# A change to a kernel

A Trainium2 kernel in raw Bass. Each change is traced through the code before it is run; then its result is given, and at the end why.

## The inputs

From the reference program:

~~~python
D_MODEL = 1024
BATCH = 1
SEQ = 512
DEPTH = 1
N_ATT_HEADS = 8
HEAD_DIM = 64
ATT_WIDTH = N_ATT_HEADS * HEAD_DIM
Q_BLOCK = 128
CONV_WIDTH = 512
CONV_K = 3
N_GROUPS = 4
EXPERTS_PER_GROUP = 4
N_EXPERTS = N_GROUPS * EXPERTS_PER_GROUP
TOP_K_IN_GROUP = 2
D_EXPERT = 256
PLE_DIM = 256
EPS = 1e-6
NEG_INF = -1e30
PROJ_SIZES = (ATT_WIDTH, ATT_WIDTH, ATT_WIDTH, N_ATT_HEADS,
              CONV_WIDTH, CONV_WIDTH, CONV_WIDTH, D_MODEL, D_MODEL)
PROJ_WIDTH = 3 * ATT_WIDTH + N_ATT_HEADS + 3 * CONV_WIDTH + 2 * D_MODEL
GRID_W = 64
CTX_LEN = 256
RET_HEADS = 8
RET_QK_DIM = 64
RET_V_DIM = 128
RET_QK_WIDTH = RET_HEADS * RET_QK_DIM
RET_V_WIDTH = RET_HEADS * RET_V_DIM
CHUNK = 128
ROPE_BASE = 10000.0
FOURIER_GROUPS = 4
FOURIER_GROUP_DIM = 128
FOURIER_WIDTH = FOURIER_GROUPS * FOURIER_GROUP_DIM
Q_OFF = 0
K_OFF = Q_OFF + RET_QK_WIDTH
V_OFF = K_OFF + RET_QK_WIDTH
G_OFF = V_OFF + RET_V_WIDTH
F_OFF = G_OFF + RET_V_WIDTH
IN_COLS = F_OFF + FOURIER_WIDTH
def setup_inputs(seed=0):
    out = dict(first_inputs(seed))
    for name, value in second_inputs(seed + 1).items():
        if name != "x":
            out[name + "_2"] = value
    return out
def setup_inputs(seed=0):
    import zlib
    import numpy as np
    out = dict(_drawn_inputs(seed))
    spreads = {}
    factors = {'q_norm_g': 4.123,
     'k_norm_g': 5.447,
     'b_rg': 6.3,
     'b_re': 7.76,
     'ple_norm_g': 6.836,
     'b_mod_2': 6.312,
     'norm1_w_2': 6.115,
     'b_branch_gate_2': 39.984,
     'norm2_w_2': 4.328,
     'conv_b_2': 8.0}
    for name, (base, spread) in spreads.items():
        noise = np.random.default_rng([zlib.crc32(name.encode()), seed]).standard_normal(out[name].shape)
        drawn = base * np.exp(spread * noise) if base else spread * noise
        out[name] = __import__('jax').numpy.asarray(drawn.astype(out[name].dtype))
    for name, factor in factors.items():
        out[name] = (out[name] * factor).astype(out[name].dtype)
    return out
~~~

## The kernel

This version passes the check below. Parts that the changes do not touch are left out, as marked.

~~~python
from contextlib import ExitStack
import numpy as np
import concourse.bass as bass
from concourse import mybir
F32 = mybir.dt.float32
F32R = mybir.dt.float32r
I32 = mybir.dt.int32
ALU = mybir.AluOpType
ACT = mybir.ActivationFunctionType
AX = mybir.AxisListType
P = 128
T = 512
D = 1024
KC = D // P
NT = T // P
# ... lines 16 to 24 left out
GROUPS, PER_GROUP = 4, 4
EXPERTS = GROUPS * PER_GROUP
ROUTE = GROUPS + EXPERTS
# ... lines 28 to 53 left out
N_ATT, N_MOE, N_PLE, N_RET, N_FFN, N_OUT = range(6)
# ... lines 55 to 60 left out
TOP = 2
PAIRS = TOP * T
EXTRA = PAIRS // P - 1
SLOTS = EXPERTS + EXTRA
STEPS = SLOTS
UNITS = 3 * STEPS
NOWHERE = 4096
RC_U = 0
RC_PLACE = RC_U + P
RC_TIE = RC_PLACE + P
RC_CODE = RC_TIE + 16
RC_LEVEL = RC_CODE + 2 * TOP * NT
RC_FULL = RC_LEVEL + 3
RC_HOME = RC_FULL + 3
RC_OWN = RC_HOME + EXPERTS
RC_SLOT = RC_OWN + EXPERTS
RC_AWAY = RC_SLOT + SLOTS
RC_UPTO = RC_AWAY + 2 * SLOTS
RC_COLS = RC_UPTO + EXTRA
def shape_constants():
# ... lines 81 to 102 left out
    four, expert = np.arange(4), np.arange(EXPERTS)
# ... lines 104 to 106 left out
    tail = np.concatenate([P * np.arange(1, 4), P * np.arange(1, 4), EXPERTS - 1 - expert, expert, np.arange(SLOTS),
                           np.full(2 * SLOTS, NOWHERE / P), np.arange(EXTRA)])
# ... lines 109 to 122 left out
def build(nc, a, const, out):
    scratch_c = nc.dram_tensor("scratch_c", [HEADS, T], F32, kind="Internal").ap()
    h_rows = nc.dram_tensor("h_rows", [T, D], F32, kind="Internal").ap()
    y_rows = nc.dram_tensor("y_rows", [PAIRS, D], F32, kind="Internal").ap()
    scratch_x = nc.dram_tensor("scratch_x", [P, KC * T], F32, kind="Internal").ap()
    root = ExitStack()
    with root:
# ... lines 130 to 219 left out
        with ExitStack() as s:
            hot = buffers(s)("hot", [P, TOP * NT, P])
# ... lines 222 to 229 left out
        at_row = sb("at_row", [P, 2, SLOTS], I32)
        last_row = sb("last_row", [P, 1])
        comb_s = sb("comb_s", [P, SLOTS])
        pl = sb("pl", [P, KC, T])
        with ExitStack() as s:
            sb = buffers(s)
            ctx_x = sb("ctx_x", [P, KC, CTX])
            ctx_sq = sb("ctx_sq", [P, KC, CTX])
            sig = sb("sig", [P, 2, T])
            ctx_pre = sb("ctx_pre", [P, 2, CTX])
            ctx_r = sb("ctx_r", [P, CTX])
        with ExitStack() as s:
            sb = buffers(s)
            y_sb = sb("y_sb", [P, D])
            act_u = sb("act_u", [P, 2, 2 * P])
# ... lines 245 to 250 stand in the diff
            h32 = buffers(s)("h32", [P, KC, T])
        with ExitStack() as s:
            y_back = buffers(s)("y_back", [P, TOP, NT, D])
        raw_more = [sb(f"raw_more{j}", [P, 16, P]) for j in range(2)]
        hg = [sb(f"hg{j}", [P, D]) for j in range(2)]
        wr_raw = sb("wr_raw", [P, KC, ROUTE])
        rc = sb("rc", [P, RC_COLS])
        b_route = sb("b_route", [P, ROUTE])
        rt = sb("rt", [P, NT, ROUTE])
        versus = sb("versus", [P, NT * 5, 4, 4])
        beaten = sb("beaten", [P, NT, ROUTE])
        g_mask = sb("g_mask", [P, NT, GROUPS])
        g_exp = sb("g_exp", [P, NT, GROUPS])
        chosen = sb("chosen", [P, NT, EXPERTS])
        choice = sb("choice", [P, TOP, NT, EXPERTS])
        picked = sb("picked", [P, TOP, NT, EXPERTS])
        value = sb("value", [P, TOP, NT])
        home = sb("home", [P, TOP, NT])
        place = sb("place", [P, TOP, NT])
        slot_of = sb("slot_of", [P, TOP, NT])
        comb = sb("comb", [P, TOP, NT])
# ... lines 272 to 274 left out
        over = sb("over", [P, EXPERTS, 3])
        extra = sb("extra", [P, 1 + EXPERTS])
        ahead = sb("ahead", [P, EXPERTS])
        beyond = sb("beyond", [P, EXPERTS])
        past = sb("past", [P, TOP * NT, 3])
        tiles = sb("tiles", [P, TOP * NT])
        in_slot = sb("in_slot", [P, TOP * NT, SLOTS])
        coded = sb("coded", [P, TOP * NT, 2, SLOTS])
        passed = sb("passed", [P, EXTRA, EXPERTS - 1])
# ... lines 284 to 316 left out
            step = sb("step", [P, 2, 4])
# ... lines 318 to 333 left out
        psum = root.enter_context(nc.psum_tensor("psum", [P, 8, T], F32))
        G = semaphores(
# ... lines 336 to 342 left out
            "pre_ready", "h_hi_ready", "h_lo_ready",
# ... lines 344 to 378 left out
        def half_slot(pe, j, half, tile_of, bank, chunks=KC, between=None):
# ... lines 380 to 399 left out
        def add_square(dve, r, c, norms=None):
# ... lines 401 to 405 left out
            else:
                dve.wait_ge(G["ss_added"], 8 * (r - 1) + c)
                dve.tensor_tensor(ss[:, :], ss[:, :], sq[:, c % 2, :], ALU.add).then_inc(G["ss_added"], 1)
# ... lines 409 to 422 left out
        def norm_hi(act, n, shift=None, between=None):
            for c in range(KC):
# ... lines 425 to 429 left out
                ins.then_inc(G["h_hi_ready"], 1)
# ... lines 431 to 437 left out
        def norm_lo(dve, n, c, shift=None):
            dve.wait_ge(G["h_hi_ready"], 8 * n + c + 1)
# ... lines 440 to 442 left out
            else:
                ins = dve.scalar_tensor_tensor(out=h_lo[:, c, :], in0=pre[:, c % 2, :], scalar=shift(c),
                                               in1=hi, op0=ALU.add, op1=ALU.subtract)
# ... lines 446 to 453 left out
        S = semaphores("x_in0", "x_in1", "v_in", "small_in", "x_turned", "v_copied", "x_sq", "x_diag")
# ... lines 455 to 520 left out
        def start_vector(dve):
            dve.memset(eps[:, :], EPS).then_inc(H["t_y"], 1)
            dve.memset(u_zero, 0.0).then_inc(M["m_y_lo"], 1)
            dve.memset(ones[:, :], 1.0).then_inc(W["wm_free"], 2)
            dve.memset(silu_c[:, 0:4, :], 0.0).then_inc(W["wm_mod"], 1)
            dve.memset(silu_c[:, 4:8, :], 0.0).then_inc(W["wm_silu"], 1)
# ... lines 527 to 571 left out
        def forget_scalar(act):
# ... lines 573 to 582 left out
            act.wait_ge(W["wm_mod"], 1)
            act.wait_ge(W["wm_silu"], 1)
            act.wait_ge(S["v_copied"], 1)
            for v in range(2):
                act.activation(silu_c[:, :, v:v + 1], vec[:, V_C + 8 * v:V_C + 8 * v + 8]
                               .rearrange("p (k o) -> p k o", o=1), ACT.Silu).then_inc(W["wm_silu"], 1)
        def forget_vector(dve):
# ... lines 590 to 596 left out
            dve.tensor_tensor_scan(c_row[:, :], f_one, f_z, 0.0, ALU.mult, ALU.add).then_inc(FG["c_row"], 1)
# ... lines 598 to 607 left out
        W = semaphores("wm_silu", "wm_in0", "wm_in1", "wm_free", "wm_mod")
        def mod_load(sp, m, k):
            sp.wait_ge(W["wm_free"], 8 * m + k - 7)
            sp.dma_start(wm_raw[:, k % 2, :], a["w_mod_2"][k * P:(k + 1) * P, bass.ds(4 * T * m - 4 * T, 4 * T)])\
              .then_inc(W[f"wm_in{k % 2}"], 16)
        def mod_product(pe, m, k):
            if k == 0:
                pe.wait_ge(W["wm_silu"], 3)
                pe.wait_ge(W["wm_mod"], 3 * m - 2)
            pe.wait_ge(W[f"wm_in{k % 2}"], 64 * m + 16 * (k // 2) - 48)
# ... lines 618 to 620 left out
            done.then_inc(W["wm_free"], 1)
        def mod_copy(act, m):
            act.wait_ge(W["wm_free"], 8 * m + 2)
            act.wait_ge(M["m_qk"], 2 * m + 1)
            act.activation(mod_row[:, :], psum[:, MODS, :], ACT.Copy).then_inc(W["wm_mod"], 1)
        def mod_turn(pe, m):
            pe.wait_ge(W["wm_mod"], 3 * m - 1)
            for b in range(4):
                done = pe.transpose(psum[:, MODS, b * P:(b + 1) * P], mod_row[:, b * P:(b + 1) * P], ident)
            done.then_inc(W["wm_mod"], 1)
        def mod_bias(dve, m):
            dve.wait_ge(W["wm_mod"], 3 * m)
            block = psum[:, MODS, :].rearrange("p (b i w) -> p i b w", b=4, i=4)
            for v in range(2):
                done = dve.tensor_tensor(mod[:, bass.ds(16 * m - 16, 16), v].rearrange("p (i b) -> p i b", b=4),
                                         block[:, :, :, v],
                                         vec[:, bass.ds(V_BMOD + 16 * m - 16, 16)].rearrange("p (i b) -> p i b", b=4),
                                         ALU.add)
            done.then_inc(W["wm_mod"], 1)
# ... lines 640 to 695 left out
        def turn_y(pe, m, u):
            pe.wait_ge(M["m_y_tok"], 4 * m + u + 1)
            pe.wait_ge(M["m_y_lo"], 4 * m + u + 1)
            if isinstance(m, int):
                pe.wait_ge(W["wm_mod"], 10)
# ... lines 701 to 875 left out
        def mix_vector(dve):
            forget_vector(dve)
            def soften(m, u):
# ... lines 879 to 883 left out
                dve.scalar_tensor_tensor(out=prob[:, :, 0:n], in0=psum[:, S0:S0 + 2, 0:n], scalar=HEAD_DIM ** -0.5,
                                         in1=bias_qk[:, :, 0:n], op0=ALU.mult, op1=ALU.add).then_inc(M["m_logits"], 1)
# ... lines 886 to 927 left out
            def pair(m, rest, take_y):
# ... lines 929 to 950 left out
                for i in (1, 2):
                    dve.wait_ge(M["m_conv"], 3 * m + i)
                    dve.scalar_tensor_tensor(out=pre[:, 1, :], in0=u_pad[:, i:i + T], scalar=taps(m, i),
                                             in1=pre[:, 1, :], op0=ALU.mult, op1=ALU.add).then_inc(M["m_conv"], 1)
# ... lines 955 to 1000 left out
            def step(m, later):
                g = G_MERGE + 2 * m
                if not later:
                    rest[0]()
                pe.wait_ge(G["lo_ready"], g + 1)
                if later:
                    pe.wait_ge(MG["g_gb"], 2 * m)
                else:
                    pe.wait_ge(M["m_ga"], 8)
                for half in range(2):
                    half_slot(pe, j, half, of_pairs, half)
                    if not later:
                        rest[1 + half]()
                if later:
                    pe.wait_ge(MG["g_sum"], 2 * m)
                else:
                    rest[3]()
                    pe.wait_ge(M["m_y_lo"], 17)
                    pe.wait_ge(M["m_yc_lo"], 4)
                pe.wait_ge(G["lo_ready"], g + 2)
                for half in range(2):
                    for part in range(2):
                        for k in range(4):
                            t, c = of_pairs(half, 4 * part + k), 4 * part + k
                            to = psum[:, 4 + 2 * part + half, :]
                            pe.matmul(to, w_hi[1 - j][:, t, :], d_hi[:, c, :], start=(k == 0), stop=False)
                            pe.matmul(to, w_hi[1 - j][:, t, :], d_lo[:, c, :], start=False, stop=False)
                            done = pe.matmul(to, w_lo[1 - j][:, t, :], d_hi[:, c, :], start=False, stop=(k == 3))
                    done.then_inc(G["chunk_done"], 1)
# ... lines 1030 to 1034 left out
            def step(m, later):
                g = G_MERGE + 2 * m
                if not later:
                    rest[0]()
                split_hi(act, g + 1, 1 - j)
                for i in range(2):
                    if not later:
                        rest[1 + i]()
                    act.wait_ge(G["chunk_done"], 2 * g + i + 1)
                    if later:
                        act.wait_ge(MG["g_lo"], 2 * m + i - 1)
                    act.activation(gb[:, i, :], psum[:, i, :], ACT.Sigmoid).then_inc(MG["g_gb"], 1)
                if not later:
                    rest[3]()
                split_hi(act, g + 2, j)
                for i in range(2):
                    act.wait_ge(MG["g_sum"], 2 * m + i + 1)
                    act.activation(m_hi[:, bass.ds(2 * m + i, 1), :], gb[:, i:i + 1, :], ACT.Copy)\
                       .then_inc(MG["g_hi"], 1)
# ... lines 1054 to 1056 left out
        def merge_vector(dve, rest):
            j = G_MERGE % 2
            def step(m, later):
                g = G_MERGE + 2 * m
                if not later:
                    rest[0]()
                split_lo(dve, g + 1, 1 - j)
                if not later:
                    for left in rest[1:]:
                        left()
                split_lo(dve, g + 2, j)
                for i in range(2):
                    dve.wait_ge(G["chunk_done"], 2 * g + i + 3)
                    dve.wait_ge(MG["g_gb"], 2 * m + i + 1)
                    dve.tensor_tensor(gb[:, i, :], gb[:, i, :], psum[:, 6 + i, :], ALU.mult).then_inc(MG["g_terms"], 1)
                    dve.tensor_tensor(sq[:, i:i + 1, :], ga[:, bass.ds(2 * m + i, 1), :], psum[:, 4 + i:5 + i, :],
                                      ALU.mult).then_inc(MG["g_terms"], 1)
                    dve.wait_ge(MG["g_terms"], 4 * m + 2 * i + 2)
                    dve.tensor_tensor(gb[:, i, :], gb[:, i, :], sq[:, i, :], ALU.add).then_inc(MG["g_sum"], 1)
                    dve.wait_ge(MG["g_hi"], 2 * m + i + 1)
                    dve.tensor_tensor(m_lo[:, bass.ds(2 * m + i, 1), :], gb[:, i:i + 1, :],
                                      m_hi[:, bass.ds(2 * m + i, 1), :].bitcast(F32), ALU.subtract)\
                       .then_inc(MG["g_lo"], 1)
# ... lines 1080 to 1107 left out
        def add_vector(dve, g0, j0, r, norms, by=None, tiles=(16,) * 4, between={}):
            for s in range(4):
# ... lines 1110 to 1113 left out
                for i in range(2):
# ... lines 1115 to 1119 left out
                    if by is None:
                        ins = dve.tensor_tensor(x[:, c, :], x[:, c, :], bank, ALU.add)
                    else:
                        ins = dve.scalar_tensor_tensor(out=x[:, c, :], in0=bank, scalar=by(c), in1=x[:, c, :],
                                                       op0=ALU.mult, op1=ALU.add)
# ... lines 1125 to 1162 left out
        def embed_chunk(pe, c):
            if c == 0:
                pe.wait_ge(L["p_split"], 2)
                pe.wait_ge(G["lo_ready"], G_PLE + 1)
            if c == 3:
                pe.wait_ge(G["x_ready"], 8 * R_WO + 8)
            if c >= 5:
                pe.wait_ge(L["p_done"], c - 4)
            for k in range(2):
                done = product(pe, psum[:, EMBED_BANKS[c], :], G_PLE % 2, 8 * k + c, p_hi, p_lo, k, k == 1)
            done.then_inc(G["chunk_done"], 1) if c in (3, 7) else done.then_inc(L["p_bank"], 1)
        def copy_embedded(act, c):
            act.wait_ge(*((G["chunk_done"], 2 * G_PLE + 1 + c // 4) if c in (3, 7) else (L["p_bank"], c + 1 - c // 4)))
            act.activation(pl[:, c, :], psum[:, EMBED_BANKS[c], :], ACT.Copy).then_inc(L["p_done"], 1)
        E = semaphores("e_wr", "e_matched", "e_chain", "e_shift", "e_exp", "e_routed", "e_hot", "e_stored",
                       "e_hg0", "e_hg1", "e_in0", "e_in1", "e_in2", "e_in3", "e_whi", "e_wlo", "e_used",
                       "e_turned", "e_hi", "e_lo", "e_silu", "e_hid", "e_ycopy", "e_ystore")
        CHOSEN, PLACED, COMBINED, WEIGHED, TABLED, LAST_PICKED = 1, 2, 3, 4, 5, 6
        SCORED, RANKED, MATCHED, LISTED, SHARED = 1, 6, KC + 2, KC + 3, KC + 4
# ... lines 1182 to 1188 stand in the diff
                    eng.dma_start(wr_raw[:, :, c0:c0 + n], a[src].rearrange("(k p) n -> p k n", p=P))\
                       .then_inc(E["e_wr"], 16)
            for src, c0, n in (("b_rg", 0, GROUPS), ("b_re", GROUPS, EXPERTS)):
                eng.dma_start(b_route[:, c0:c0 + n], a[src].rearrange("(o n) -> o n", o=1).to_broadcast([P, n]))\
                   .then_inc(E["e_wr"], 16)
            eng.dma_start(rc[:, :], const["route"]).then_inc(E["e_wr"], 16)
        def route_tensor(pe):
            for c in range(3):
                embed_chunk(pe, c)
            norm_mean(pe, N_MOE)
            for c in range(3, 5):
                embed_chunk(pe, c)
            pe.wait_ge(E["e_wr"], 80)
            for c in range(KC):
                pe.wait_ge(G["pre_ready"], 8 * N_MOE + c + 1)
# ... lines 1204 to 1207 left out
            def turn_rows(c):
                if c >= 2:
                    pe.wait_ge(G["h_hi_ready"], 8 * N_MOE + c - 1)
                for i in range(NT):
                    done = pe.transpose(psum[:, 2 + c % 2, i * P:(i + 1) * P], h32[:, c, i * P:(i + 1) * P], ident)
                done.then_inc(E["e_matched"], 1)
            for c in range(4):
                turn_rows(c)
            pe.wait_ge(E["e_routed"], CHOSEN)
            pe.matmul(psum[:, ROUTE_BANK, RANK0:RANK0 + NT * EXPERTS], rc[:, RC_U:RC_U + P],
                      chosen[:, :, :].rearrange("p i e -> p (i e)"), start=True, stop=False)
            for i in range(NT):
                for later in range(i + 1, NT + 1):
                    c0 = RANK0 + later * EXPERTS
                    done = pe.matmul(psum[:, ROUTE_BANK, c0:c0 + EXPERTS], ones[:, :], chosen[:, i, :], start=False,
                                     stop=(i == NT - 1))
# ... lines 1224 to 1240 stand in the diff
                act.wait_ge(E["e_matched"], SCORED + c + 1 + c // 4)
                act.activation(h_tok[:, :, c * P:(c + 1) * P],
                               psum[:, 2 + c % 2, :].rearrange("p (i n) -> p i n", n=P), ACT.Copy)\
                   .then_inc(G["h_hi_ready"], 1)
            for c in range(5):
                copy_embedded(act, c)
            unit_hi(act, 0)
            for c in range(4):
                copy_rows(c)
            for n, shifted in enumerate((g_exp[:, :, :], gap[:, :])):
                act.wait_ge(E["e_shift"], n + 1)
# ... lines 1252 to 1259 stand in the diff
                dve.scalar_tensor_tensor(out=h32[:, c, :], in0=x[:, c, :], scalar=vec[:, V_FFN_G + c:V_FFN_G + c + 1],
                                         in1=rstd[:, :], op0=ALU.mult, op1=ALU.mult).then_inc(G["pre_ready"], 1)
            unit_lo(dve, 0)
            n = [0]
            def step(ins):
                n[0] += 1
                ins.then_inc(E["e_chain"], 1)
                dve.wait_ge(E["e_chain"], n[0])
            def wide(v, w):
                return v.rearrange("p (i o) -> p i o", o=1).to_broadcast([P, v.shape[1], w])
            def rows(v, m):
                return v.rearrange("p (o n) -> p o n", o=1).to_broadcast([P, m, v.shape[1]])
            def const_row(col, w):
                return rc[:, col:col + w]
# ... lines 1274 to 1279 left out
            step(dve.tensor_tensor(rt[:, :, :], psum[:, ROUTE_BANK, 0:P].rearrange("p (i n) -> p i n", n=32)[:, :, 0:ROUTE],
                                   rows(b_route[:, :], NT), ALU.add))
# ... lines 1282 to 1285 left out
            step(dve.tensor_tensor(flat_versus, flat_versus, rows(const_row(RC_TIE, 16), NT * 5), ALU.is_gt))
            step(dve.tensor_reduce(beaten[:, :, :].rearrange("p i (s e) -> p (i s) e", e=4), versus[:, :, :, :], AX.X, ALU.add))
# ... lines 1288 to 1292 left out
            dve.scalar_tensor_tensor(out=four(chosen[:, :, :]), in0=in_group, scalar=float(TOP), in1=by_group, op0=ALU.is_lt,
                                     op1=ALU.mult).then_inc(E["e_routed"], 1)
            for j in range(TOP):
                step(dve.scalar_tensor_tensor(out=four(choice[:, j, :, :]), in0=in_group, scalar=float(j), in1=by_group,
                                              op0=ALU.is_equal, op1=ALU.mult))
            step(dve.tensor_reduce(g_top[:, :], rt[:, :, 0:GROUPS], AX.X, ALU.max))
            dve.tensor_tensor(g_exp[:, :, :], rt[:, :, 0:GROUPS], wide(g_top[:, :], GROUPS), ALU.subtract)\
               .then_inc(E["e_shift"], 1)
            for j in range(TOP):
                step(dve.tensor_tensor(picked[:, j, :, :], choice[:, j, :, :], rt[:, :, GROUPS:ROUTE], ALU.mult))
            step(dve.tensor_reduce(value[:, :, :], picked[:, :, :, :], AX.X, ALU.add))
            dve.tensor_tensor(gap[:, :], value[:, 1, :], value[:, 0, :], ALU.subtract).then_inc(E["e_shift"], 1)
            for j in range(TOP):
                step(dve.tensor_tensor(picked[:, j, :, :], choice[:, j, :, :], rows(const_row(RC_OWN, EXPERTS), NT), ALU.mult))
            step(dve.tensor_reduce(home[:, :, :], picked[:, :, :, :], AX.X, ALU.add))
            step(dve.memset(extra[:, 0:1], 0.0))
# ... lines 1309 to 1314 stand in the diff
            step(dve.tensor_tensor(beyond[:, :], ahead[:, :], const_row(RC_HOME, EXPERTS), ALU.add))
            step(dve.tensor_tensor(flat_choice(picked), flat_choice(choice), flat_rank
                                   .rearrange("p (o n) -> p o n", o=1).to_broadcast([P, TOP, NT * EXPERTS]), ALU.mult))
            step(dve.tensor_reduce(place[:, :, :], picked[:, :, :, :], AX.X, ALU.add))
            by_pair = lambda v: v[:, :, :].rearrange("p j i -> p (j i)")
            step(dve.tensor_tensor(past[:, :, :], wide(by_pair(place), 3), rows(const_row(RC_FULL, 3), TOP * NT), ALU.is_ge))
            step(dve.tensor_reduce(tiles[:, :], past[:, :, :], AX.X, ALU.add))
            step(dve.scalar_tensor_tensor(out=by_pair(place), in0=tiles[:, :], scalar=-float(P), in1=by_pair(place), op0=ALU.mult,
                                          op1=ALU.add))
            step(dve.tensor_tensor(by_expert(picked), by_expert(choice), rows(beyond[:, :], TOP * NT), ALU.mult))
            step(dve.tensor_reduce(slot_of[:, :, :], picked[:, :, :, :], AX.X, ALU.add))
            step(dve.scalar_tensor_tensor(out=by_pair(slot_of), in0=tiles[:, :], scalar=1.0, in1=by_pair(slot_of), op0=ALU.is_ge,
                                          op1=ALU.mult))
            step(dve.tensor_tensor(by_pair(home), by_pair(home), tiles[:, :], ALU.add))
            step(dve.tensor_tensor(slot_of[:, :, :], slot_of[:, :, :], home[:, :, :], ALU.add))
            slots = slot_of[:, :, :].rearrange("p j i -> p (j i)")
            step(dve.tensor_tensor(in_slot[:, :, :], wide(slots, SLOTS), rows(const_row(RC_SLOT, SLOTS), TOP * NT), ALU.is_equal))
            codes = rc[:, RC_CODE:RC_LEVEL].rearrange("p (n v o) -> p n v o", v=2, o=1).to_broadcast([P, TOP * NT, 2, SLOTS])
            dve.tensor_tensor(coded[:, :, :, :], in_slot[:, :, :].rearrange("p n (o s) -> p n o s", o=1)
                              .to_broadcast([P, TOP * NT, 2, SLOTS]), codes, ALU.mult).then_inc(E["e_hot"], 1)
            places = place[:, :, :].rearrange("p j i -> p (j i)")
            for m in range(TOP * NT):
                dve.tensor_scalar(hot[:, m, :], const_row(RC_PLACE, P), places[:, m:m + 1], None, ALU.is_equal)\
                   .then_inc(E["e_hot"], 1)
            dve.wait_ge(E["e_matched"], LISTED)
            listed = psum[:, ROUTE_BANK, LIST0:LIST0 + 2 * SLOTS]
            dve.tensor_copy(at_row[:, :, :], listed.rearrange("p (v s) -> p v s", v=2)).then_inc(E["e_routed"], 1)
            step(dve.tensor_copy(last_row[:, :], listed[:, SLOTS - 1:SLOTS]))
            dve.wait_ge(E["e_exp"], 2)
            step(dve.tensor_reduce(g_sum[:, :], g_exp[:, :, :], AX.X, ALU.add))
            step(dve.scalar_tensor_tensor(out=g_sum[:, :], in0=gap[:, :], scalar=1.0, in1=g_sum[:, :], op0=ALU.add, op1=ALU.mult))
            step(dve.reciprocal(comb[:, 0, :], g_sum[:, :]))
            step(dve.tensor_tensor(comb[:, 1, :], comb[:, 0, :], gap[:, :], ALU.mult))
            dve.tensor_tensor(in_slot[:, :, :], in_slot[:, :, :], wide(comb[:, :, :].rearrange("p j i -> p (j i)"), SLOTS),
                              ALU.mult).then_inc(E["e_routed"], 1)
            step(dve.tensor_tensor(passed[:, :, :], rows(ahead[:, 1:EXPERTS], EXTRA),
                                   wide(const_row(RC_UPTO, EXTRA), EXPERTS - 1), ALU.is_le))
            assert n[0] == ROUTE_STEPS, n
        def route_late(dve):
            dve.wait_ge(E["e_matched"], SHARED)
            dve.tensor_copy(comb_s[:, :], psum[:, ROUTE_BANK, COMB0:COMB0 + SLOTS])\
               .then_inc(E["e_routed"], 1)
            dve.tensor_reduce(table_f[:, :], passed[:, :, :], AX.X, ALU.add).then_inc(G["h_lo_ready"], 8)
            dve.wait_ge(G["h_lo_ready"], 8 * N_MOE + 8)
# ... lines 1359 to 1369 left out
        def tokens_of(s):
            b = HT_BANK if s else HID_BANK
# ... lines 1372 to 1374 left out
        def moe_sync(sp):
# ... lines 1376 to 1378 left out
            expert = list(range(EXPERTS)) + [None] * EXTRA
            def load(u, pieces):
# ... lines 1381 to 1383 left out
                elif u % 2:
                    sp.wait_ge(G["lo_ready"], G_PLE + u // 2)
                elif u == 2:
# ... lines 1387 to 1389 left out
            def load_in(n, part):
                if n == EXPERTS and part == 0:
                    sp.wait_ge(E["e_routed"], TABLED)
                if expert[n] is None:
                    expert[n] = sp.value_load(table[0:1, n - EXPERTS:n - EXPERTS + 1], min_val=0, max_val=EXPERTS - 1)
# ... lines 1395 to 1401 left out
            def store_tokens():
                to = h_rows.rearrange("(i p) d -> p i d", p=P)
                for half in range(2):
                    sp.wait_ge(G["h_hi_ready"], 8 * N_MOE + 4 * half + 4)
                    sp.dma_start(to[:, :, half * T:(half + 1) * T], h_tok[:, :, half * T:(half + 1) * T])\
# ... lines 1407 to 1412 left out
                else:
                    load_down(n - 1)
                if n == 4:
                    sp.wait_ge(E["e_matched"], SHARED)
                    sp.dma_start(tokens[:, :], const["tokens"]).then_inc(E["e_wr"], 16)
                if n == 8:
                    sp.wait_ge(E["e_routed"], LAST_PICKED)
                    sp.dma_start(ctx_in[:, :, :], a["ctx_2"].rearrange("(i p) n -> p i n", p=P)).then_inc(L["ctx_in"], 16)
            load_down(STEPS - 1)
        def moe_gpsimd(pool):
            pool.wait_ge(G["chunk_done"], 2 * (G_WO + 3) + 2)
# ... lines 1424 to 1430 stand in the diff
                                        bounds_check=T - 1, oob_is_err=False).then_inc(E[f"e_hg{s % 2}"], 16)
            def store_y(s):
                pool.indirect_dma_start(y_rows, bass.IndirectOffsetOnAxis(ap=at_row[:, 1, s:s + 1], axis=0),
                                        y_sb[:, :], None, bounds_check=PAIRS - 1, oob_is_err=False)\
                    .then_inc(E["e_ystore"], 16)
# ... lines 1436 to 1448 stand in the diff
                    store_y(n - 1)
            pool.wait_ge(E["e_ystore"], 16 * SLOTS)
            wait_unit_lo(pool, UNITS - 1)
            pool.wait_ge(E["e_turned"], tokens_turned(SLOTS - 1))
            from_rows = y_rows.rearrange("(j i p) d -> p j i d", j=TOP, p=P)
            for half in range(2):
                for j in range(TOP):
                    pool.dma_start(y_back[:, j, :, half * T:(half + 1) * T], from_rows[:, j, :, half * T:(half + 1) * T])\
                        .then_inc(E[f"e_hg{half}"], 16)
        def hidden_turned(n):
            return 2 * n + 3 - n // (SLOTS - 1)
        def tokens_turned(s):
            return 2 * s if s else 1
        def unit_hi(act, u):
            if u >= UNITS:
                return
            b = u % 4
            act.wait_ge(E[f"e_in{b}"], 32 * (u // 4) + 32)
            if u >= 4:
                act.wait_ge(E["e_used"], u - 3)
            elif u % 2:
                act.wait_ge(G["chunk_done"], 2 * (G_WO + 3 + u // 2) + 2)
            act.activation(u_hi[b][:, :, :], raw_of(u)[:, :, :], ACT.Copy).then_inc(E["e_whi"], 1)
        def unit_lo(eng, u):
            if u >= UNITS:
                return
            b = u % 4
            eng.wait_ge(E["e_whi"], u + 1)
            eng.tensor_tensor(u_lo[b][:, :, :], raw_of(u)[:, :, :], u_hi[b][:, :, :].bitcast(F32), ALU.subtract)\
               .then_inc(E["e_wlo"], 1)
        def pick_bank(c):
# ... lines 1480 to 1495 stand in the diff
            def share():
                pe.wait_ge(E["e_routed"], COMBINED)
                for n in range(TOP * NT):
                    done = pe.matmul(psum[:, ROUTE_BANK, COMB0:COMB0 + SLOTS], hot[:, n, :], in_slot[:, n, :],
                                     start=(n == 0), stop=(n == TOP * NT - 1))
                done.then_inc(E["e_matched"], 1)
            def gate_up(n, part):
                u = unit_in(n, part)
                b, to = u % 4, psum[:, n % 2, :].rearrange("p (h f) -> p h f", h=2)
                if part == 0:
                    pe.wait_ge(E["e_lo"], tokens_turned(n))
# ... lines 1507 to 1519 left out
            def turn_hidden(n):
# ... lines 1521 to 1523 left out
                of_j = hid[:, n % 2, :].rearrange("p (f j) -> p j f", j=2)
                for j in range(2):
                    done = pe.transpose(psum[:, HID_BANK + n % 2, j * P:(j + 1) * P], of_j[:, j, :], ident)
                done.then_inc(E["e_turned"], 1)
            def down(n):
                u = unit_down(n)
                b = u % 4
                if n:
                    pe.wait_ge(E["e_ycopy"], n)
                else:
                    pe.wait_ge(L["p_done"], 7)
                pe.wait_ge(E["e_lo"], hidden_turned(n))
                wait_unit_lo(pe, u)
                for j in range(2):
                    t_hi, t_lo = g_hi[:, n % 2, j, :], g_lo[:, n % 2, j, :]
                    for half in range(2):
                        to, c0 = psum[:, Y_BANK + half, :], j * D + half * T
                        pe.matmul(to, t_hi, flat(u_hi[b])[:, c0:c0 + T], start=(j == 0), stop=False)
# ... lines 1542 to 1548 stand in the diff
                if n:
                    turn_hidden(n - 1)
                if n + 1 < SLOTS:
                    turn_tokens(n + 1)
                gate_up(n, 1)
                if n:
                    down(n - 1)
            turn_hidden(STEPS - 1)
            down(STEPS - 1)
            pe.wait_ge(E["e_lo"], LAST)
            pe.wait_ge(E["e_routed"], LAST_PICKED)
            y_hi, y_lo = (flat(v[(SLOTS - 2) % 2]) for v in (s_hi, s_lo))
            for c in range(KC):
                if c >= 6:
                    pe.wait_ge(E["e_chain"], ROUTE_STEPS + c - 5)
                pe.matmul(psum[:, pick_bank(c), :], y_hi[:, c * P:(c + 1) * P], last_pick, start=True, stop=False)
                pe.matmul(psum[:, pick_bank(c), :], y_lo[:, c * P:(c + 1) * P], last_pick, start=False, stop=True)\
                  .then_inc(E["e_turned"], 1)
            for c in range(KC):
                if c % 4 == 0:
                    pe.wait_ge(E["e_chain"], ROUTE_STEPS + KC + c // 4 + 1)
                if c >= 4:
                    pe.wait_ge(G["x_ready"], 8 * R_MOE + c - 3)
                for i in range(NT):
                    done = pe.transpose(psum[:, c % 4, i * P:(i + 1) * P], y_back[:, 0, i, c * P:(c + 1) * P], ident)
                done.then_inc(L["turned"], 1)
        def moe_scalar(act):
            def tokens_hi(s):
                if s == 1:
                    wait_unit_lo(act, 0)
                act.wait_ge(E["e_turned"], tokens_turned(s))
                act.activation(s_hi[s % 2][:, :, :], tokens_of(s), ACT.Copy).then_inc(E["e_hi"], 1)
            def copy_y(n):
                act.wait_ge(E["e_used"], unit_down(n) + 1)
# ... lines 1583 to 1593 stand in the diff
                if n >= 2:
                    act.wait_ge(E["e_hid"], n - 1)
                act.activation(act_u[:, n % 2, :], psum[:, n % 2, 0:2 * P], ACT.Silu).then_inc(E["e_silu"], 1)
                unit_hi(act, 3 * n + 4)
                if n:
                    copy_y(n - 1)
                unit_hi(act, 3 * n + 5)
                act.wait_ge(E["e_turned"], hidden_turned(n))
                if n >= 2:
                    act.wait_ge(E["e_used"], unit_down(n - 2) + 1)
                act.activation(g_hi[:, n % 2, :, :], psum[:, HID_BANK + n % 2, 0:2 * P].rearrange("p (j t) -> p j t", j=2),
                               ACT.Copy).then_inc(E["e_hi"], 1)
                if n + 2 < SLOTS:
                    tokens_hi(n + 2)
                unit_hi(act, 3 * n + 6)
            act.wait_ge(E["e_used"], UNITS)
            act.activation(flat(s_hi[(SLOTS - 2) % 2]).rearrange("p (b t) -> p b t", b=2), psum[:, Y_BANK:Y_BANK + 2, :],
                           ACT.Copy).then_inc(E["e_hi"], 1)
            split_hi(act, G_PG, G_PG % 2)
            for c in range(KC):
                square(act, R_MOE, c)
        def moe_vector(dve):
# ... lines 1616 to 1624 stand in the diff
            for n in range(STEPS):
                dve.wait_ge(E["e_silu"], n + 1)
                if n >= 2:
                    dve.wait_ge(E["e_turned"], hidden_turned(n - 2))
                dve.scalar_tensor_tensor(out=hid[:, n % 2, :], in0=psum[:, n % 2, 2 * P:4 * P], scalar=comb_s[:, n:n + 1],
                                         in1=act_u[:, n % 2, :], op0=ALU.mult, op1=ALU.mult).then_inc(E["e_hid"], 1)
                unit_lo(dve, 3 * n + 4)
                unit_lo(dve, 3 * n + 5)
                dve.wait_ge(E["e_hi"], hidden_turned(n))
                dve.tensor_tensor(g_lo[:, n % 2, :, :], psum[:, HID_BANK + n % 2, 0:2 * P].rearrange("p (j t) -> p j t", j=2),
                                  g_hi[:, n % 2, :, :].bitcast(F32), ALU.subtract).then_inc(E["e_lo"], 1)
                if n + 2 < SLOTS:
                    tokens_lo(n + 2)
                if n == 6:
                    dve.wait_ge(E["e_wr"], 96)
                    dve.tensor_scalar(last_pick, tokens[:, :], last_row[:, 0:1], None, ALU.is_equal).then_inc(E["e_routed"], 1)
                unit_lo(dve, 3 * n + 6)
            dve.wait_ge(E["e_hi"], LAST)
            mine = (SLOTS - 2) % 2
            dve.tensor_tensor(flat(s_lo[mine]).rearrange("p (b t) -> p b t", b=2), psum[:, Y_BANK:Y_BANK + 2, :],
                              flat(s_hi[mine]).rearrange("p (b t) -> p b t", b=2).bitcast(F32), ALU.subtract).then_inc(E["e_lo"], 1)
            for c in range(KC):
                dve.wait_ge(E["e_turned"], LAST + c)
                dve.tensor_tensor(x[:, c, :], x[:, c, :], psum[:, pick_bank(c), :], ALU.add).then_inc(E["e_chain"], 1)
            split_lo(dve, G_PG, G_PG % 2)
            for half in range(2):
                cols = slice(half * T, (half + 1) * T)
                dve.wait_ge(E[f"e_hg{half}"], 16 * ((SLOTS + 1 - half) // 2 + TOP))
                dve.tensor_tensor(y_back[:, 0, :, cols], y_back[:, 0, :, cols], y_back[:, 1, :, cols], ALU.add)\
                   .then_inc(E["e_chain"], 1)
            dve.wait_ge(E["e_chain"], ROUTE_STEPS + KC)
            for c in range(KC):
                dve.wait_ge(L["turned"], c + 2)
                dve.tensor_tensor(x[:, c, :], x[:, c, :], psum[:, c % 4, :], ALU.add).then_inc(G["x_ready"], 1)
                if c:
                    add_square(dve, R_MOE, c - 1, N_MOE + 1)
            add_square(dve, R_MOE, KC - 1, N_MOE + 1)
        def ple_sync(sp):
            for s in range(4):
                if s < 2:
                    wait_unit_lo(sp, UNITS - 4 + 2 * s)
                load_slot(sp, G_PG + s, (G_PG + s) % 2, pairs(a["w_pg"], s * 2 * P))
# ... lines 1667 to 1727 left out
        def ple_vector(dve):
            norm_dve(dve, N_PLE, lambda c: vec[:, V_PLE_G + c:V_PLE_G + c + 1])
            dve.wait_ge(W["wm_mod"], 10)
            for n, (v, scale, col) in enumerate(((0, 8, V_N1), (1, 8, V_N1), (0, 32, V_N2))):
                dve.scalar_tensor_tensor(out=gain[:, n, :], in0=mod[:, scale:scale + 8, v], scalar=1.0,
                                         in1=vec[:, col:col + 8], op0=ALU.add, op1=ALU.mult).then_inc(L["gains"], 1)
            for s in range(4):
# ... lines 1735 to 1738 left out
                for i in range(2):
# ... lines 1740 to 1746 left out
                    dve.tensor_tensor(x[:, c, :], x[:, c, :], sig[:, i, :], ALU.add).then_inc(G["x_ready"], 1)
# ... lines 1748 to 1759 left out
        def context_vector(dve):
# ... lines 1761 to 1767 left out
            for c in range(KC):
# ... lines 1769 to 1771 left out
                dve.scalar_tensor_tensor(out=hc_lo[:, c, :], in0=ctx_pre[:, c % 2, :], scalar=mod[:, c, 1:2],
                                         in1=hc_hi[:, c, :].bitcast(F32), op0=ALU.add, op1=ALU.subtract)\
# ... lines 1774 to 2031 left out
        def ret_states(dve, m):
# ... lines 2033 to 2035 left out
            for n in range(NT):
                for d in range(2):
# ... lines 2038 to 2040 left out
                    else:
                        dve.wait_ge(H["t_state"], 8 * m + 2 * n + d - 1)
                        ins = dve.scalar_tensor_tensor(out=state[:, d, n, :], in0=state[:, d, n - 1, :],
                                                       scalar=step[:, d, bass.ds(m, 1)], in1=block, op0=ALU.mult,
                                                       op1=ALU.add)
                    ins.then_inc(H["t_state"], 1)
        def ret_center(dve, m, h):
            dve.wait_ge(H["t_mean"], 2 * m + h + 1)
            dve.wait_ge(H["t_y"], 2 * m + h + 1)
            dve.scalar_tensor_tensor(out=cen[:, :], in0=psum[:, X0, :], scalar=-1.0 / RET_V, in1=o_buf[:, :],
                                     op0=ALU.mult, op1=ALU.add).then_inc(H["t_cen"], 1)
# ... lines 2052 to 2061 left out
        def ret_vector(dve):
# ... lines 2063 to 2069 left out
            def rotate(m, i):
# ... lines 2071 to 2077 left out
                dve.tensor_tensor(out[:, 0:T], out[:, 0:T], tmp, ALU.add).then_inc(H["t_qk"], 1)
# ... lines 2079 to 2109 left out
        def ret_gpsimd(pool):
# ... lines 2111 to 2116 left out
            pool.tensor_tensor(near[:, :, :], near[:, :, :], near_b[:, :, :], ALU.add).then_inc(H["t_tab"], 1)
# ... lines 2118 to 2139 left out
        def four_tensor(pe):
# ... lines 2141 to 2165 left out
            for t in range(12):
# ... lines 2167 to 2177 left out
                elif t < 6:
# ... lines 2179 to 2238 left out
        def four_vector(dve):
# ... lines 2240 to 2275 left out
            for c in range(KC):
# ... lines 2277 to 2286 left out
                dve.tensor_tensor(pre[:, c % 2, :], pre[:, c % 2, :], gr[:, c, :], ALU.add).then_inc(Z["z_sum"], 1)
# ... lines 2288 to 2351 left out
        def ffn_vector(dve):
            norm_dve(dve, N_FFN, lambda c: gain[:, 2, c:c + 1], lambda c: mod[:, 24 + c, 0:1])
            def body(q, n):
                g, r, j0 = G_FFN + 12 * q, R_FFN + q, G_FFN % 2
                for s in range(n):
                    at = 8 * q + s
                    split_lo(dve, g + s + 1, (j0 + s + 1) % 2, 16 if s + 1 < n else 2 * n)
                    for half in range(2):
# ... lines 2360 to 2362 left out
                        dve.scalar_tensor_tensor(out=buf[:, 1:T], in0=bank[:, 0:T - 1],
                                                 scalar=vec[:, bass.ds(V_CONV2 + col, 1)], in1=buf[:, 1:T],
                                                 op0=ALU.mult, op1=ALU.add).then_inc(V["v_conv"], 1)
                        dve.wait_ge(V["v_conv"], 4 * at + 2 * half + 1)
                        dve.scalar_tensor_tensor(out=buf[:, 0:T - 1], in0=bank[:, 1:T],
                                                 scalar=vec[:, bass.ds(V_CONV2 + 4 * FC + col, 1)],
                                                 in1=buf[:, 0:T - 1], op0=ALU.mult, op1=ALU.add)\
# ... lines 2370 to 2470 left out
~~~

## The check

Each version is built for the chip and then run in the instruction-level simulator with its race detector on. The run must end, and the outputs must be finite and agree with the reference within bounds. A version can fail by a data race, a semaphore race, a deadlock, NaN or inf, wrong values, a read of memory that it has not written, or a refusal by the build. The simulator fills memory that was never written with NaN and refuses most reads of bytes that still belong to an earlier tile.

## Change 1, to the kernel above

~~~diff
--- before.py
+++ after.py
@@ -245,6 +245,8 @@
             hid = sb("hid", [P, 2, 2 * P])
             g_hi = sb("g_hi", [P, 2, 2, P], F32R)
             g_lo = sb("g_lo", [P, 2, 2, P], F32R)
+            own = act_u[:, :, :].rearrange("p a (b n) -> p (a b) n", n=P)
+            own_key = hid[:, 0, 0:NT]
         sb = buffers(moe)
         h_tok = sb("h_tok", [P, NT, D])
         with ExitStack() as s:
@@ -1182,7 +1184,7 @@
         ROUTE_BANK, HT_BANK, Y_BANK, HID_BANK = 7, 6, 4, 2
         RANK0, LIST0, COMB0 = 2 * P, 3 * P, 3 * P + 2 * SLOTS
         LAST = 2 * SLOTS + 1
-        ROUTE_STEPS = 36
+        ROUTE_STEPS = 37
         def route_load(eng):
             for src, c0, n in (("w_rg", 0, GROUPS), ("w_re", GROUPS, EXPERTS)):
                 with nc.allow_non_contiguous_dma(reason="a few columns of weights"):
@@ -1224,17 +1226,30 @@
             done.then_inc(E["e_matched"], 1)
             for c in range(4, KC):
                 turn_rows(c)
-            for c in range(5, 7):
-                embed_chunk(pe, c)
+            of_tok = h_tok[:, :, :].rearrange("p i (f k) -> p i k f", k=KC)
+            def pick_first(k):
+                for i in range(NT):
+                    done = pe.matmul(psum[:, HID_BANK + k // 4, (k % 4) * P:(k % 4 + 1) * P], of_tok[:, i, k, :],
+                                     own[:, i, :], start=(i == 0), stop=(i == NT - 1))
+                if k == KC - 1:
+                    done.then_inc(E["e_turned"], 1)
+            pe.wait_ge(G["h_hi_ready"], 8 * N_MOE + 8)
+            pe.wait_ge(E["e_hot"], NT)
+            for k in range(4):
+                pick_first(k)
+            embed_chunk(pe, 5)
             listed = psum[:, ROUTE_BANK, LIST0:LIST0 + 2 * SLOTS]
-            pe.wait_ge(E["e_hot"], 1)
+            pe.wait_ge(E["e_hot"], NT + 1)
             pe.matmul(listed, ones[:, :], rc[:, RC_AWAY:RC_AWAY + 2 * SLOTS], start=True, stop=False)
             for n in range(TOP * NT):
-                pe.wait_ge(E["e_hot"], n + 2)
+                pe.wait_ge(E["e_hot"], NT + n + 2)
                 done = pe.matmul(listed, hot[:, n, :], coded[:, n, :, :].rearrange("p v s -> p (v s)"), start=False,
                                  stop=(n == TOP * NT - 1))
             done.then_inc(E["e_matched"], 1)
-            embed_chunk(pe, 7)
+            for k in range(4, KC):
+                pick_first(k)
+            for c in range(6, KC):
+                embed_chunk(pe, c)
         def route_scalar(act):
             norm_rstd(act, N_MOE)
             def copy_rows(c):
@@ -1252,8 +1267,7 @@
                 act.activation(shifted, shifted, ACT.Exp).then_inc(E["e_exp"], 1)
             for c in range(4, KC):
                 copy_rows(c)
-            for c in range(5, KC):
-                copy_embedded(act, c)
+            copy_embedded(act, 5)
         def route_vector(dve):
             dve.wait_ge(G["rstd_ready"], 2 * N_MOE + 2)
             for c in range(KC):
@@ -1309,6 +1323,12 @@
             dve.wait_ge(E["e_matched"], RANKED)
             flat_rank = psum[:, ROUTE_BANK, RANK0:RANK0 + NT * EXPERTS]
             total = psum[:, ROUTE_BANK, RANK0 + NT * EXPERTS:RANK0 + (NT + 1) * EXPERTS]
+            step(dve.scalar_tensor_tensor(out=own_key, in0=chosen[:, :, 0], scalar=float(PAIRS),
+                                          in1=flat_rank.rearrange("p (i e) -> p i e", e=EXPERTS)[:, :, 0],
+                                          op0=ALU.mult, op1=ALU.add))
+            for i in range(NT):
+                dve.tensor_scalar(own[:, i, :], const_row(RC_PLACE, P), float(PAIRS), own_key[:, i:i + 1], ALU.add,
+                                  ALU.is_equal).then_inc(E["e_hot"], 1)
             step(dve.tensor_tensor(over[:, :, :], wide(total, 3), rows(const_row(RC_LEVEL, 3), EXPERTS), ALU.is_gt))
             step(dve.tensor_reduce(extra[:, 1:], over[:, :, :], AX.X, ALU.add))
             step(dve.tensor_tensor_scan(ahead[:, :], ones[:, 0:EXPERTS], extra[:, 0:EXPERTS], 0.0, ALU.mult, ALU.add))
@@ -1424,7 +1444,7 @@
             for j in range(2):
                 pool.memset(hg[j][:, :], 0.0).then_inc(W["wm_silu"], 1)
             def gather(s):
-                if s >= 2:
+                if s >= 3:
                     pool.wait_ge(E["e_turned"], tokens_turned(s - 2))
                 pool.indirect_dma_start(hg[s % 2][:, :], None, h_rows,
                                         bass.IndirectOffsetOnAxis(ap=at_row[:, 0, s:s + 1], axis=0),
@@ -1436,13 +1456,13 @@
             pool.wait_ge(E["e_stored"], 32)
             pool.wait_ge(E["e_routed"], PLACED)
             pool.wait_ge(W["wm_silu"], 5)
-            for s in range(2):
+            for s in (1, 2):
                 gather(s)
             pool.memset(y_sb[:, :], 0.0).then_inc(W["wm_silu"], 1)
             pool.wait_ge(W["wm_silu"], 6)
             store_y(SLOTS - 1)
             for n in range(STEPS):
-                if n + 2 < SLOTS:
+                if 0 < n < SLOTS - 2:
                     gather(n + 2)
                 if n:
                     pool.wait_ge(E["e_ycopy"], n)
@@ -1480,16 +1500,14 @@
             return (6, 7, 0, 1, 2, 3, 6, 7)[c]
         def moe_tensor(pe):
             def turn_tokens(s):
-                pe.wait_ge(E[f"e_hg{s % 2}"], 16 * (s // 2) + 16)
+                pe.wait_ge(E[f"e_hg{s % 2}"], 16 * ((s + 1) // 2))
                 if s >= 2:
                     pe.wait_ge(E["e_lo"], tokens_turned(s - 1))
-                elif s == 1:
+                else:
                     pe.wait_ge(L["p_done"], 8)
                     pe.wait_ge(E["e_routed"], WEIGHED)
-                else:
-                    pe.wait_ge(G["h_hi_ready"], 8 * N_MOE + 8)
                 of_k = hg[s % 2][:, :].rearrange("p (f k) -> p k f", k=KC)
-                b = HT_BANK if s else HID_BANK
+                b = HT_BANK
                 for k in range(KC):
                     done = pe.transpose(psum[:, b + k // 4, (k % 4) * P:(k % 4 + 1) * P], of_k[:, k, :], ident)
                 done.then_inc(E["e_turned"], 1)
@@ -1542,7 +1560,6 @@
                         pe.matmul(to, t_hi, flat(u_lo[b])[:, c0:c0 + T], start=False, stop=False)
                         done = pe.matmul(to, t_lo, flat(u_hi[b])[:, c0:c0 + T], start=False, stop=(j == 1))
                 done.then_inc(E["e_used"], 1)
-            turn_tokens(0)
             share()
             for n in range(STEPS):
                 gate_up(n, 0)
@@ -1583,11 +1600,13 @@
                 act.wait_ge(E["e_ystore"], 16 * n + 16)
                 act.activation(y_sb[:, :].rearrange("p (b t) -> p b t", b=2), psum[:, Y_BANK:Y_BANK + 2, :], ACT.Copy)\
                    .then_inc(E["e_ycopy"], 1)
+            unit_hi(act, 1)
             tokens_hi(0)
-            unit_hi(act, 1)
+            for c in range(6, KC):
+                copy_embedded(act, c)
             unit_hi(act, 2)
+            unit_hi(act, 3)
             tokens_hi(1)
-            unit_hi(act, 3)
             act.wait_ge(E["e_stored"], 32)
             for n in range(STEPS):
                 act.wait_ge(E["e_used"], unit_in(n, 1) + 1)
@@ -1616,9 +1635,9 @@
             def tokens_lo(s):
                 dve.wait_ge(E["e_hi"], tokens_turned(s))
                 dve.tensor_tensor(s_lo[s % 2][:, :, :], tokens_of(s), s_hi[s % 2][:, :, :].bitcast(F32), ALU.subtract).then_inc(E["e_lo"], 1)
+            unit_lo(dve, 1)
             tokens_lo(0)
             route_late(dve)
-            unit_lo(dve, 1)
             unit_lo(dve, 2)
             tokens_lo(1)
             unit_lo(dve, 3)
~~~

### Trace

1. The diff in order.
   - Buffers: `own` is a [P,4,128] view of `act_u`, and `own_key` a [P,4] view of `hid`.
   - `ROUTE_STEPS` goes from 36 to 37.
   - route_tensor: `pick_first(0..7)` writes banks 2 and 3 and takes over one `e_turned` increment; `e_hot` thresholds rise by NT = 4; embed chunks 6 and 7 move later.
   - route_scalar: of `copy_embedded(5..7)` keeps only `copy_embedded(5)`.
   - route_vector: one `step` writes `own_key`; four `tensor_scalar` write `own` and raise `e_hot`.
   - moe_gpsimd: the gather of slot 0 is gone; slots 1 and 2 are primed; the loop gathers for 0 < n < 21.
   - turn_tokens: new `e_hg` formula, banks 6 and 7 only, `turn_tokens(0)` removed.
   - moe_scalar and moe_vector: units 1 and 3, tokens and chunks 6 and 7 are reordered.

2. Views and operands. `act_u` has 2 × 256 columns per partition; "p a (b n) -> p (a b) n" with n = 128 gives four contiguous blocks. `own_key` reads `chosen[:, :, 0]` from SBUF and `flat_rank` from PSUM, so there is one PSUM input, which is legal on VectorE. `step` then waits on `e_chain` before `own_key` is used as a pointer scalar, and that closes the same-engine read-after-write. The other scalar is an immediate 1024.0.

3. Are the values right? A token that chose expert 0 has key 1024 + rank; any other has at most 512. `RC_PLACE` + 1024 spans 1024..1151 if the row holds 0..127 (the line that fills it is left out, but `hot` uses the row the same way against `places`). So `own` is one-hot for ranks 0..127. `pick_first` forms `of_tok.T @ own`, [feature, place], with the same "(f k)" split that `of_k` uses. This is what transposing the gathered rows gave, with zeros in empty places.

4. Counts on `e_hot`: four for `own`, one for `coded`, eight for `hot`. PE waits for 4, then 5, then n + 6 up to 13. These agree. `ROUTE_STEPS`: one added `step`, hence 37, which the assert checks.

5. Banks 2 and 3. Last used by `turn_rows`, read by `copy_rows`. PE waits `h_hi_ready` 8*N_MOE+8 before the picks, so all eight copies have finished; the same wait covers reads of `h_tok`. Can ACT reach eight? `copy_rows(4..7)` follow the two Exp, whose `e_shift` increments come from DVE before its wait for RANKED. No cycle.

6. Do embed chunks 6 and 7 now meet `gate_up(0, 0)` in bank 0? Formerly `tokens_hi(0)` on ACT followed `copy_embedded(7)`; now `e_lo` ≥ 1 implies only p_done ≥ 6. `EMBED_BANKS` is left out. The printed waits, `down(0)` on p_done 7 for banks 4 and 5 and `turn_tokens(1)` on p_done 8 for bank 6, point to the late chunks sitting there; this is not settled. Likewise whether `s_hi[0]` shares bytes with `p_hi`, which chunks 6 and 7 still read, is decided by left-out lines.

7. Reuse of `act_u` and `hid`. The first Silu write waits `e_used` from `gate_up(0, 1)`, a later PE matmul than every pick. The Trainium skill's TensorE page says that matmuls start and complete in program order, so the reads of `own` have ended. `hid` is written after `e_silu`, further down the same chain. What occupied these bytes before is left out.

8. Front-end liveness. PE runs picks 0..3, embed 5, the list, picks 4..7, embeds 6 and 7, then `share`. ACT runs `copy_embedded(5)`, `unit_hi(1)`, `tokens_hi(0)`, copies 6 and 7, `unit_hi(2)`, `unit_hi(3)`, `tokens_hi(1)`. `tokens_hi(0)` needs `e_turned` 1, given by `pick_first(7)`. `tokens_hi(1)` needs 2, from `turn_tokens(1)`, which needs p_done 8 and WEIGHED. DVE reaches `route_late` after `tokens_lo(0)`, which needs nothing later. The printed lines let this part flow.

9. `turn_tokens` on the `e_hg` counts. SLOTS = 16 + 7 = 23. Slot 1 waits 16 on `e_hg1`; slot 2 waits 16 on `e_hg0`; slot 3 waits 32; slot 22 waits 16*(23//2) = 176. The gathers are 1 and 2 up front, then n = 1..20 gives 3..22. Even slots 2, 4, ..., 22 are eleven, so `e_hg0` reaches 176 by slot 22; odd slots 1..21 are eleven, so `e_hg1` also reaches 176. Reuse of the buffers: `gather(2)` finds `hg[0]` memset (`wm_silu` 5), and `gather(3)` waits `tokens_turned(1)` = 2. These hold.

10. Who else waits on `e_hg0`? At the end of moe_vector, in lines that the diff leaves alone: `dve.wait_ge(E[f"e_hg{half}"], 16 * ((SLOTS + 1 - half) // 2 + TOP))`. For half 0 that is 16*(24//2 + 2) = 16*14 = 224. For half 1 it is 16*(23//2 + 2) = 16*13 = 208.
    Supply for half 0: eleven gathers plus the two `y_back` loads with `E[f"e_hg{half}"]`, thirteen DMAs of 16, 208 in all. Before the change slot 0 gave a twelfth gather and 224 was exact. For half 1, eleven plus two gives 208, which is met.

11. Could anything else supply the missing 16? The other printed increments of `e_hg0` are none: `store_y` uses `e_ystore` and the weights use `e_in0`..`e_in3`. Had a left-out line added 16 in the earlier version, that version's wait of 224 would have been loose; its count matches the printed DMAs exactly, and nothing in the diff adds one.

12. Consequence. DVE stops at the half 0 wait with `e_hg0` at 208. The sum into `y_back` never issues, so `e_chain` stays short of `ROUTE_STEPS + KC + 1`. PE waits for that value before the transposes of `y_back`, `L["turned"]` never rises, and x is never completed. Pool has issued all its DMAs, so nothing can release it.

13. Weighing. The starved wait on `e_hg0` is certain on every schedule: 224 asked, 208 available. The open questions of step 6 would come earlier as data races, but rest on unseen allocations. The forecast is a hang at the end of the expert phase.

Verdict before the run: it deadlocks (chance of passing: 3 in 100).

### Result

The version failed with a data race.

~~~text
RaceCondition: Single-core race (core 0)
WRITE(act_u) without proper synchronization with prior op WRITE(h_tok) which is Activation instruction #207, but this WRITE is only synchronized with Activation instructions through #206.
Prior Instruction I-1451 : ACT Activation wait:S[e_matched]>=4 out=[dt.float32@h_tok_set+256:[[4096, 128], [1024, 4], [1, 128]]] in=[dt.float32@psum_set+1024:[[4096, 128], [1, 512]], 0, 1, 0] func=ActivationFunctionType.Copy  update:S[h_hi_ready]++1
Current Instruction I-9722 : DVE TensorScalarPtr out=[dt.float32@act_u_set+256:[[512, 128], [1, 128]]] in=[dt.float32@rc_set+128:[[402, 128], [1, 128]], 1024, dt.float32@hid_set+2:[[512, 128], [1, 1]]] op0=AluOpType.add reverse0=False op1=AluOpType.is_equal reverse1=False apply_transpose=False is_tensor_scalar_addr=False is_scalar_tensor_tensor=False is_tensor_tensor_scan=False negate_second_output=False  update:S[e_hot]++1
~~~

## Trying a fix

The current instruction is DVE's write of `own[:, 2, :]` (`act_u` offset 256). The prior one is ACT's `copy_rows(2)` into `h_tok`, whose `e_matched` wait is 1+2+1 = 4. `y_sb`, `act_u` and `hid` leave their stack before `h_tok` is allocated, so they are its columns 0..1023, 1024..1535 and 1536..2047: `own` and `own_key` overwrite rows that the picks need. Delaying them cannot help, since picks read both. `pl[:, 7, :]` has the exact size, and chunks 6 and 7 of `pl` are written only after `tokens_hi(0)` has seen every pick. The same overlap lets Pool's `y_sb` memset race `pick_first(4..7)`, which run after LISTED; it needs `e_turned` 1. Step 10's wait, 224 against 208, also needs SLOTS // 2 gathers per half.

~~~diff
--- before.py
+++ after.py
@@ -246,6 +246,6 @@
             g_hi = sb("g_hi", [P, 2, 2, P], F32R)
             g_lo = sb("g_lo", [P, 2, 2, P], F32R)
-            own = act_u[:, :, :].rearrange("p a (b n) -> p (a b) n", n=P)
-            own_key = hid[:, 0, 0:NT]
+            own = pl[:, 7, :].rearrange("p (i n) -> p i n", n=P)
+            own_key = pl[:, 6, 0:NT]
         sb = buffers(moe)
         h_tok = sb("h_tok", [P, NT, D])
@@ -1459,4 +1459,5 @@
             for s in (1, 2):
                 gather(s)
+            pool.wait_ge(E["e_turned"], 1)
             pool.memset(y_sb[:, :], 0.0).then_inc(W["wm_silu"], 1)
             pool.wait_ge(W["wm_silu"], 6)
@@ -1669,5 +1670,5 @@
             for half in range(2):
                 cols = slice(half * T, (half + 1) * T)
-                dve.wait_ge(E[f"e_hg{half}"], 16 * ((SLOTS + 1 - half) // 2 + TOP))
+                dve.wait_ge(E[f"e_hg{half}"], 16 * (SLOTS // 2 + TOP))
                 dve.tensor_tensor(y_back[:, 0, :, cols], y_back[:, 0, :, cols], y_back[:, 1, :, cols], ALU.add)\
                    .then_inc(E["e_chain"], 1)
~~~

The one-hot rows leave `h_tok` intact, and ACT refills `pl` chunks 6 and 7 only after `e_turned` 1. Pool's new wait depends on PE picks that never need Pool, so it adds no cycle. Both halves now ask 16 * 13 = 208, which is supplied. Left open are left-out lines: what shared the bytes of `pl` earlier, `EMBED_BANKS`, and whether `s_hi[0]` shares bytes with `p_hi` while chunks 6 and 7 are still embedded. A pass is likelier than not. Chance of passing: 66 in 100.

The patched version passed the check.

The pass bears out `pl` as a home for both views and the count of 208; the patched version was not run on a chip. It cures the fault and keeps the whole change. Whether the `y_sb` memset would have failed without its new wait was not run alone. The step 6 doubts, left open in the forecast, raised no failure.

## Why change 1 failed

Bytes of a closed `with ExitStack() as s:` block go to tensors allocated after it, so a view of `act_u` or `hid` is safe only while `h_tok` is dead. The block columns given in the try are inferred from the order of allocation, counted from the scope's start. The message fits them: `act_u` column 256 is then `h_tok` column 1280, where the second run of `copy_rows(2)` starts. Before the change the first Silu write stood behind `act.wait_ge(E["e_stored"], 32)`, after the rows had been stored.

DVE waits only RANKED = 6. The rank matmuls follow `turn_rows(3)`, whose wait `8 * N_MOE + c - 1` proves copies 0 and 1 but not copy 2. Even those two, already ordered, had token data destroyed. A chip would be harmed (not run there).

For the wait of steps 10 to 12 the rule is that a threshold must not exceed the increments left to supply it.

The trace in hindsight. Step 7 went wrong. It tested later writers of `act_u` and closed with "What occupied these bytes before is left out". The occupant was printed: `h_tok` is allocated just after the block holding `act_u` closes. Step 2 likewise checked shape, not lifetime, and step 5 guarded `h_tok` reads without asking what aliases them.

Step 9 is right about `hg` and its counts, but no step saw that picks 4 to 7 made the reads of `h_tok` outlast `e_stored` and PLACED, the waits in front of Pool's `y_sb` memset. PLACED comes from the list matmuls, issued before those picks.

The count in steps 10 to 12 holds; the run stopped short of that wait, and the patched version asks what is supplied. Step 13 and the verdict were wrong to forecast a hang as the failure of this run, since the data race stopped it first.

To carry over. When a change gives a scoped buffer a new use, or keeps a tensor that may share its bytes in use for longer, list the tensors that can share those bytes, those allocated after the scope closes among them, and check which of them are live at that moment; a wait that protects the old use may not cover the new one.
